# A change to a kernel

A Trainium2 kernel in raw Bass. Each change is traced through the code before it is run; then its result is given, and at the end why.

## The inputs

From the reference program:

~~~python
D_MODEL = 1024
BATCH = 1
SEQ = 256
DEPTH = 1
GRID_W = 64
CTX_LEN = 256
D_MIX = D_MODEL
D_POOL = D_MIX // 2
POOL_WINDOWS = (2, 4, 8, 16)
POOL_GW = D_POOL // len(POOL_WINDOWS)
D_ATTN = D_MIX - D_POOL
NA_HEADS = 8
NA_HEAD_DIM = D_ATTN // NA_HEADS
NA_KH_MAX = 8
NA_KW = 16
D_IN = D_POOL + 3 * D_ATTN
PEER_HEADS = 8
PEER_NKEYS = 128
PEER_N_EXPERTS = PEER_NKEYS * PEER_NKEYS
PEER_TOPK = 16
PEER_DKEY = 256
PEER_TOKEN_BLOCK = 128
N_MOD = 6
EPS = 1e-6
HG_HEADS = 8
HG_DK = 128
HG_DV = 128
HG_WIDTH = HG_HEADS * HG_DK
HG_VWIDTH = HG_HEADS * HG_DV
HG_CHUNK = 64
NSA_HEADS = 16
NSA_KV = 4
NSA_GROUP = NSA_HEADS // NSA_KV
NSA_DH = 64
NSA_WIDTH = NSA_HEADS * NSA_DH
NSA_KVW = NSA_KV * NSA_DH
CMP_LEN = 32
CMP_STRIDE = 16
CMP_HIDDEN = 256
SEL_BLOCK = 64
SEL_TOPK = 16
WINDOW = 512
Q_BLOCK = 64
ROPE_THETA = 500000.0
ROPE_DIM = NSA_DH // 4
D_FF = 4 * D_MODEL
PLE_DIM = 256
NEG = -1e30
N_IN = int(sum(IN_SIZES))
_drawn_inputs = setup_inputs
def setup_inputs(seed=0):
    out = dict(first_inputs(seed))
    for name, value in second_inputs(seed + 1).items():
        if name != "x":
            out[name + "_2"] = value
    return out
def setup_inputs(seed=0):
    import zlib
    import numpy as np
    out = dict(_drawn_inputs(seed))
    spreads = {}
    factors = {'ada_b': 3.403, 'norm1_g': 3.552, 'na_rpb': 8.0, 'cmp_pe_k_2': 8.0, 'norm2_g': 3.219}
    for name, (base, spread) in spreads.items():
        noise = np.random.default_rng([zlib.crc32(name.encode()), seed]).standard_normal(out[name].shape)
        drawn = base * np.exp(spread * noise) if base else spread * noise
        out[name] = jnp.asarray(drawn.astype(out[name].dtype))
    for name, factor in factors.items():
        out[name] = (out[name] * factor).astype(out[name].dtype)
    return out
~~~

## The kernel

This version passes the check below. Parts that the changes do not touch are left out, as marked.

~~~python
from contextlib import ExitStack
import math
import numpy as np
import concourse.bass as bass
from concourse import mybir
P = 128
T = 256
TT = T // P
D = 1024
C = D // P
RING = 4
UNIT = 2048
# ... lines 13 to 17 left out
TOPK = 16
PEER_H = 8
NKEYS = 128
N_EXPERTS = NKEYS * NKEYS
N_BUF = 10
N_BUF1 = 7
MLP_N = 16
SLOTS = PEER_H * TOPK
GROUP = 2
# ... lines 27 to 33 stand in the diff
QUERIES = EARLY_QUERIES + tuple(QUERY_AFTER.values())
KEY_AFTER = {2: (0, 1), **{g + 4: q for g, q in QUERY_AFTER.items()}}
QUERY_TAKEN_AFTER = {0: (0, 1), **{g + 3: q for g, q in QUERY_AFTER.items()}}
KEY_TAKEN_AFTER = {g + 2: q for g, q in KEY_AFTER.items()}
PQ = 6
GATE2_AFTER, X_NAT1_AFTER = 46, 48
CMP = (T - 32) // 16 + 1
HG_H = 8
NSA_H = 16
# ... lines 43 to 53 left out
UNITS = {}
LATE_GATE = {"gb": 0, "w_out2": 1, "mlp": 2, "ple_gate": 3}
_n = 0
for _name, _count in (("ada", 8), ("w_in", 8), ("band", 1), ("w_out", 4), ("wq", 8)):
    UNITS[_name] = _n
    _n += _count - (len(STAY) if _name == "wq" else 0)
QUERY_UNIT = {k: UNITS["wq"] + k - sum(s < k for s in STAY) for k in range(8) if k not in STAY}
for _t in range(TT):
    for _name, _count in (("hq_hf", 8), ("hi_hg", 8), ("nsa", 8), ("vs_vw", 2), ("ga", 4), ("wk1", 2), ("wv1", 2),
                          ("branch_a", 4), ("gb", 4), ("branch_b", 4), ("w_out2", 4),
                          ("ple", 1), ("mlp", 32), ("ple_gate", 4)):
        if _t == 0 and _name == "ple_gate":
            continue
        if _t == 1 and _name in LATE_GATE:
            UNITS["late_gate", LATE_GATE[_name]] = _n
            _n += 1
        UNITS[_name, _t] = _n
        _n += _count
N_UNITS = _n
STAY_AT = (UNITS["w_out"] + 3) // RING
LOOP_FROM = STAY_AT + 1
ADA_ROW = 8
N_ADA = 16
ADA_RING = 3
COLS = {}
_n = 0
for _name, _count in (("ada_b", 48), ("norm1_g", 8), ("norm2_g", 8), ("c", 8), ("c_ctx", 8),
                      ("pool_scale", 4), ("pre_mix", 8), ("pre_mlp", 8), ("lb_logits", 16)):
    COLS[_name] = (_n, _count)
    _n += _count
N_COLS = _n
ROWS = {"final_g": 0, "post_mix": 1, "post_mlp": 2, "ple": 3}
CONST2 = {}
# ... lines 87 to 125 left out
        half = 1 << level
# ... lines 127 to 138 left out
def build(nc, weights, ada_weights, x, ctx_in, cols_in, rows_in, gnorm_in, const1, const2, rpb, pool_w, keys_in, experts,
          gate_w, pe_t, w2_in, p_t, out):
    with ExitStack() as stack:
# ... lines 142 to 145 left out
        ring = [sb(f"ring{s}", [P, UNIT]) for s in range(RING)]
        res = sb("res", [P, TT, D])
        act_t = sb("act_t", [P, C, T])
        cols = sb("cols", [P, N_COLS])
        c1 = sb("c1", [P, 2 * P + GRID + 32])
        mod = sb("mod", [P, 6, C, 2])
        scale_t = sb("scale_t", [P, 3, C])
# ... lines 153 to 178 left out
        ctx_t = a1.take(C, T)
# ... lines 180 to 186 left out
        mix_t = a1.take(C, T)
# ... lines 188 to 196 left out
        silu_c = a1.take(C, 32)
# ... lines 198 to 216 left out
        best = a2.take(TT, P)
        best_i = a2.take(4 * TOPK)
        part_a = a2.take(4 * TOPK)
        part_af = a2.take(4 * TOPK)
        chosen = a2.take(3, 4 * TOPK)
        KEYS_AT = ARENA - HP * NKEYS
        BUF_AT = KEYS_AT - N_BUF * UNIT
        assert a2.at <= BUF_AT and a1.at <= KEYS_AT, (a2.at, a1.at)
# ... lines 225 to 231 stand in the diff
        summed = arena[:, BUF_AT + 5 * UNIT - D:BUF_AT + 5 * UNIT]
        ROW1_BUF = 1 + TURN.index(5)
        row1 = bufs1[ROW1_BUF][:, 0:D]
        diag = sb("diag", [P, 4, P])
        lbt = sb("lbt", [P, 6, C])
        ostat = sb("ostat", [P, 4, 16])
        a3 = Area(KEPT)
        c2 = a3.take(N_CONST2)
        gnorm = a3.take(P)
        gw = a3.take(C, 48)
# ... lines 242 to 254 left out
        class Own:
            def __init__(self, t):
# ... lines 257 to 263 left out
                self.nq = a.take(8, P) if t else act_t[:, :, P:T]
# ... lines 265 to 300 left out
        banks = stack.enter_context(nc.psum_tensor("bank", [P, 8 * 512], F32))
        psum = [banks[:, b * 512:b * 512 + 512] for b in range(8)]
        loaded = [sem(f"unit_loaded{s}") for s in range(RING)]
        passed = [sem(f"unit_passed{s}") for s in range(RING)]
        filled = [sem(f"bank_filled{b}") for b in range(8)]
        emptied = [sem(f"bank_emptied{b}") for b in range(8)]
# ... lines 307 to 315 left out
        stay_loaded = {k: sem(f"query_unit_loaded{k}") for k in STAY}
# ... lines 317 to 321 left out
        weighted_ready = sem("weighted_ready")
# ... lines 323 to 326 left out
        root = sem("root")
# ... lines 328 to 370 left out
        JOB = {}
        bank_of, turn_of = [], []
        ring_at = {}
        LOW, HIGH = (0, 1, 2, 3), (4, 5, 6, 7)
        def jobs(name, n, ring=LOW):
            JOB[name] = len(bank_of)
            for _ in range(n):
                b = ring[ring_at.get(ring, 0) % len(ring)]
                ring_at[ring] = ring_at.get(ring, 0) + 1
                turn_of.append(bank_of.count(b))
                bank_of.append(b)
        def sums(name, n):
            jobs(name, n, HIGH)
        sums("ada01", 1), jobs("ada_row", ADA_ROW), jobs("x_t", 4)
        for k in range(8):
            if k == 2:
                jobs("ctx_t", 4)
            jobs(("w_in", k), 1 if k < 4 else 2)
        for v in range(2, 6):
            sums(f"ada{v}", 1)
        jobs("pool", 2), jobs("pool_y", 2), jobs("gate1", 2)
        MOST = (0, 1, 2, 3, 4, 5)
        LAST = (6, 7)
        def attention_jobs(name, rounds, between=(), ring=MOST):
            for r in range(rounds + 1):
                if r < rounds:
                    for par in range(2):
                        jobs((name, "s", 2 * r + par), 1, ring)
                if r:
                    for par in range(2):
                        jobs((name, "t", 2 * r - 2 + par), 1, ring)
                if r in between:
                    jobs((name, "between", r), 1, ring)
        N_NA = NA_H * TT
        attention_jobs("na", N_NA // 2, ring=(0, 1, 2, 3, 6))
# ... lines 406 to 412 stand in the diff
                jobs(("wq", *QUERY_AFTER[g]), 1)
            if g in KEY_AFTER:
                jobs(("key", *KEY_AFTER[g]), 1)
        jobs(("x_nat", 0), 2, (4, 5)), jobs("peer", 2, (6, 7))
        jobs("gate2", 2, (2, 3)), jobs(("x_nat", 1), 2, (0, 1))
        GB_AT = ((1, 2), (2, 5))
        AT_ROUNDS = (NSA_G, NSA_H // 2)
        AT_FROM = (0, 2 * NSA_G)
        for t in range(TT):
            low, high = (LOW, HIGH) if t else ((2, 3, 4, 5), (6, 7))
            jobs(("u_t", t), 2, low), jobs(("hqf", t), 4, low)
            if t:
                jobs(("h_t", 0), 2, low)
            jobs(("hi_hg", t), 4, low)
            for n in range(8):
                if n % 2 == 0:
                    jobs(("nsa", t, n // 2), 1, low)
                jobs(("level", t, n), 2, low)
            if t:
                jobs("across", 2, low)
            jobs(("vsw", t), 1, low), jobs(("gates", t), 1, low), jobs(("o", t), 2, low), jobs(("ga", t), 2, low)
            jobs(("cmp_row", t), 2, low), jobs(("ya_t", t), 2, low), jobs(("rope", t), 3, low)
            jobs(("cmp_hid", t), 1, low), jobs(("cmp_out", t), 2, low), jobs(("cmp_s", t), 1, low)
            jobs(("branch_a", t), 2, high), jobs(("cmp_t", t), 1, low)
            attention_jobs(("at", t), AT_ROUNDS[t], (0,) * t + GB_AT[t], MOST if t else low)
            jobs(("at_sum", t), NSA_H // 2, LAST), jobs(("branch_b", t), 2, high)
            if t:
                jobs(("late_gate", 1), 1, high)
            jobs(("m_t", t), 2, low), jobs(("w_out2", t), 2, high), jobs(("ple", t), 2, high)
            if t:
                jobs(("late_gate", 2), 1, high)
            jobs(("v_t", t), 2, low), jobs(("up", t), MLP_N, low), jobs(("mlp", t), 2, high)
            if t:
                jobs(("late_gate", 3), 1, high)
                jobs(("h_t", t), 2, low), jobs(("ple_gate", t), 4, high)
# ... lines 448 to 450 left out
        RES_AT = counts(*(("w_out", t) for t in range(TT)),
# ... lines 452 to 454 left out
        ROOT_AT = counts(*((n, t) for n in range(3) for t in range(TT)), *((n, 0) for n in range(3, 7)), (3, 1), (4, 1), (7, 0),
                         *((n, 1) for n in range(5, 8)), (8, 0), (8, 1))
        MERGED_AT = counts(*((name, t) for name in ("mix", "ple") for t in range(TT)))
        def bank(j):
            return psum[bank_of[j]]
        def is_filled(eng, j):
            eng.wait_ge(filled[bank_of[j]], turn_of[j] + 1)
# ... lines 462 to 466 left out
        def key_job(k, t):
            return JOB["key", k, t]
# ... lines 469 to 500 left out
        def _(sp):
            sp.dma_start(cols[:], cols_in).then_inc(cols_loaded, 16)
            sp.dma_start(c1[:], const1).then_inc(c1_loaded, 16)
            def first(s):
                sp.dma_start(ring[s][:], weights[s]).then_inc(loaded[s], 16)
            def again(i, s):
                sp.wait_ge(passed[s], i)
                sp.dma_start(ring[s][:], weights[i * RING + s]).then_inc(loaded[s], 16)
            first(0)
            first(1)
            sp.dma_start(res[:], x.rearrange("(t p) d -> p t d", p=P)).then_inc(x_loaded, 16)
            first(2)
            first(3)
            for s in range(RING):
                again(1, s)
            again(2, 0)
            again(2, 1)
            sp.dma_start(ctx_nat, ctx_in.rearrange("(t p) d -> p t d", p=P)).then_inc(ctx_loaded, 16)
            again(2, 2)
            again(2, 3)
            sp.dma_start(row, rows_in[0:1, :].broadcast_to([P, D])).then_inc(row_loaded, 16)
            def stay(k):
                sp.dma_start(stay_at[k], weights[N_UNITS + STAY.index(k)]).then_inc(stay_loaded[k], 16)
            for i in range(3, LOOP_FROM):
                for s in range(RING):
                    again(i, s)
                if i == STAY_AT:
                    sp.wait_ge(weighted_ready, N_ADA)
                    sp.wait_ge(root, ROOT_AT[1, 1])
                    for k in STAY:
                        stay(k)
            with sp.Fori(LOOP_FROM, N_UNITS // RING) as i:
                for s in range(RING):
                    sp.wait_ge(passed[s], i)
                    sp.dma_start(ring[s][:], weights[bass.ds(i * RING + s, 1)].rearrange("a p n -> (a p) n"))\
                      .then_inc(loaded[s], 16)
            for s in range(N_UNITS % RING):
                sp.wait_ge(passed[s], N_UNITS // RING)
                sp.dma_start(ring[s][:], weights[N_UNITS // RING * RING + s]).then_inc(loaded[s], 16)
            sp.wait_ge(res_ready, RES_AT["ple", 0])
            sp.dma_start(out[0:P, :], res[:, 0, :]).then_inc(stored, 16)
            for k in range(2):
                at = slice(k * 512, k * 512 + 512)
                sp.wait_ge(res_ready, RES_AT["ple", 1] + k)
                sp.dma_start(out[P:2 * P, at], res[:, 1, at]).then_inc(stored, 16)
            sp.wait_ge(stored, 48)
        @block.gpsimd
        def _(pool):
# ... lines 549 to 553 left out
            for a in range(N_ADA):
                if a >= ADA_RING:
                    pool.wait_ge(weighted_ready, a - ADA_RING + 1)
# ... lines 557 to 563 left out
            pool.wait_ge(bias_loaded, 64)
            pool.wait_ge(c1_loaded, 16)
            flat = bias.rearrange("p t h (i c) -> p (t h i) c", c=GRID)
            nc.gpsimd.tensor_tensor(flat, flat, win_mask.unsqueeze(1).broadcast_to([P, 64, GRID]), ALU.add)\
                .then_inc(bias_masked, 1)
            for k in range(SLOTS):
                for c in chunk_at(0, k):
                    pool.wait_ge(expert_ready, c + 1)
                if k == 0:
# ... lines 573 to 578 stand in the diff
                    bufs[k % N_BUF], None, experts,
                    bass.IndirectOffsetOnAxis(expert[:, 0, k:k + 1].bitcast(U32), 0),
                    bounds_check=N_EXPERTS - 1, oob_is_err=False).then_inc(gathered[k % N_BUF], 16)
            pool.wait_ge(expert_ready, len(CHUNKS))
            pool.dma_start(c2, const2).then_inc(const2_loaded, 16)
            pool.dma_start(gnorm, gnorm_in.broadcast_to([P, P])).then_inc(const2_loaded, 16)
            pool.dma_start(gw, gate_w).then_inc(const2_loaded, 16)
            pool.dma_start(pt, p_t).then_inc(const2_loaded, 16)
            pool.dma_start(pe_cols, pe_t).then_inc(const2_loaded, 16)
# ... lines 588 to 591 left out
            for k in range(SLOTS):
                if k == 0:
                    is_filled(pool, JOB["key", 7, 1])
                elif k <= len(TURN):
                    last = TURN[k - 1]
                    pool.wait_ge(freed[last], len(range(last, SLOTS, N_BUF)))
                elif k < N_BUF1:
                    is_filled(pool, JOB["wq", 4, 1])
# ... lines 600 to 606 left out
        def _(pe):
            mm = nc.tensor.matmul
            def unit(u):
                pe.wait_ge(loaded[u % RING], 16 * (u // RING + 1))
                return ring[u % RING]
            def pass_previous(ins, u):
                if u:
                    ins.then_inc(passed[(u - 1) % RING], 1)
# ... lines 615 to 618 left out
            def ada_row_job(k):
                w = unit(UNITS["ada"] + k).rearrange("p (c n) -> p c n", c=C)
                j = JOB["ada_row"] + k
                b = open_job(j)
                for c in range(C):
# ... lines 624 to 626 left out
                    if c == 0:
                        pass_previous(last, UNITS["ada"] + k)
# ... lines 629 to 636 left out
            def sum_weighted(n, b, at, step):
                pe.wait_ge(weighted_ready, n + 1)
# ... lines 639 to 649 left out
            def transposed_job(u, j, src, first=True):
                w = unit(u).rearrange("p (c n) -> p c n", c=C)
                b = open_job(j)
                for m in range(2):
                    for c in range(C):
                        last = mm(b[:, m * T:m * T + T], w[:, c, m * P:m * P + P], src[:, c, :],
                                  start=(c == 0), stop=(c == C - 1))
# ... lines 657 to 659 left out
            def natural_job(u, j, src, first=True):
                w = unit(u).rearrange("p (c n) -> p c n", c=C)
                b = open_job(j)
                for t in range(TT):
                    for c in range(C):
                        last = mm(b[:, t * 256:t * 256 + 256], src[:, c, t * P:t * P + P], w[:, c, :],
                                  start=(c == 0), stop=(c == C - 1))
# ... lines 667 to 669 left out
            def row_units(name, units, n, src, final=True):
                for k in range(4):
                    open_job(JOB[name] + k)
                for k in range(n):
                    w = unit(UNITS[units] + k)
                    for r in range(2):
                        for t in range(TT):
                            for half in range(2):
# ... lines 678 to 681 left out
                                if r == 0 and t == 0 and half == 0:
                                    pass_previous(last, UNITS[units] + k)
# ... lines 684 to 694 left out
            def gate_rows(name, v):
                for k in range(2):
                    b = open_job(JOB[name] + k)
                    for m in range(4):
                        last = mm(b[:, m * P:m * P + P], mod[:, v, 4 * k + m, 0:1].broadcast_to([P, P]), ident,
# ... lines 700 to 735 left out
            for k in range(8):
                u, j = UNITS["w_in"] + k, JOB["w_in", k]
# ... lines 738 to 740 left out
                if k < 2:
                    natural_job(u, j, act_t)
                elif k < 4:
                    transposed_job(u, j, act_t)
                else:
# ... lines 746 to 749 left out
                    job(u, j, act_t)
# ... lines 751 to 758 left out
            band = unit(UNITS["band"]).rearrange("p (s g t) -> p s g t", s=TT, g=4)
            for k in range(2):
                b = open_job(JOB["pool"] + k)
                for m in range(2):
                    g = 2 * k + m
                    for s in range(TT):
                        last = mm(b[:, m * T:m * T + T], px[:, k, s, m * P:m * P + P], band[:, s, g, :],
                                  start=(s == 0), stop=(s == TT - 1))
                        if k == 0 and m == 0 and s == 0:
                            pass_previous(last, UNITS["band"])
# ... lines 769 to 794 left out
            def na_values(r):
                s = JOB["na"] + r
                b = open_job(s)
                for par in range(2):
                    is_emptied(pe, JOB["na", "t", 2 * r + par])
                for m in range(4):
                    v = vx if m < 2 else vc
                    for par in range(2):
                        h, lo = 2 * (r % 4) + par, par * DH
                        last = mm(b[lo:lo + DH, 0:P], v[:, h // 4, m % 2, (h % 4) * DH:(h % 4) * DH + DH],
# ... lines 805 to 810 stand in the diff
                for r in range(2):
                    for half in range(2):
                        j = JOB["w_out"] + 2 * t + half
# ... lines 814 to 823 stand in the diff
                    return
                k = OUT_AT[r]
                if k == 0:
                    for part in range(2):
                        is_emptied(pe, JOB["pool_y"] + part)
                        open_job(JOB["w_out"] + part)
                if k == 2:
                    for part in range(4):
                        is_emptied(pe, JOB["na"] + part)
                out_unit(0, k)
            attention(N_NA // 2, 2, na_scores, na_transposes, na_values, out_between)
            def h2_turn(t):
                pe.wait_ge(hat_ready, HAT_AT[2, t])
                for k in range(2):
                    j = JOB["h2_t", t] + k
                    b = open_job(j)
# ... lines 840 to 845 stand in the diff
            for k in range(2, 4):
                open_job(JOB["w_out"] + k)
            out_unit(1, 0)
            h2_turn(0)
            out_unit(1, 1)
            pe.wait_ge(keys_loaded, 16)
            def query_unit(k):
                if k not in STAY:
                    return unit(QUERY_UNIT[k]).rearrange("p (c n) -> p c n", c=C)
                pe.wait_ge(stay_loaded[k], 16)
                return stay_at[k].rearrange("p (c n) -> p c n", c=C)
            def x_nat_half(t, half):
                j = JOB["x_nat", t] + half
                b = open_job(j)
                for m in range(4):
                    last = nc.tensor.transpose(b[:, m * P:m * P + P], act_t[:, 4 * half + m, t * P:t * P + P], ident)
                last.then_inc(filled[bank_of[j]], 1)
# ... lines 863 to 872 stand in the diff
                b = open_job(j)
                for m in range(2):
                    for c in range(C):
                        last = mm(b[:, m * P:m * P + P], w[:, c, m * P:m * P + P], act_t[:, c, t * P:t * P + P],
                                  start=(c == 0), stop=(c == C - 1))
                        if m == 0 and c == 0:
                            pass_used_up(last)
                last.then_inc(filled[bank_of[j]], 1)
                if t and k not in STAY and k < 7:
                    used_up.append(QUERY_UNIT[k])
            def tile_key(k, t):
                is_emptied(pe, JOB["wq", k, t])
                j = JOB["key", k, t]
                b = open_job(j)
                query = query_home(k, t)
                for z in range(2):
                    last = mm(b[:, z * P:z * P + P], query[:, z, :],
                              keys[:, (2 * k + z) * P:(2 * k + z) * P + P], start=True, stop=True)
                last.then_inc(filled[bank_of[j]], 1)
            for k in range(2):
                is_emptied(pe, JOB["h2_t", 0] + k)
            tile_query(0, 0)
            x_nat_half(0, 0)
            tile_key(0, 0)
# ... lines 897 to 908 stand in the diff
                is_emptied(pe, JOB["h2_t", 1] + k)
            tile_query(0, 1)
            for half in range(2):
                open_job(JOB["peer"] + half)
            for k in range(SLOTS):
                pe.wait_ge(diag_ready, k + 1)
                for half in range(2):
                    j = JOB["peer"] + half
                    last = mm(bank(j), diag[:, k % 4, :], bufs[k % N_BUF][:, D + half * 512:D + half * 512 + 512],
                              start=(k == 0), stop=(k == SLOTS - 1))
                    if half == 0:
                        pass_used_up(last)
# ... lines 921 to 924 left out
                if k % GROUP == GROUP - 1:
                    g = k // GROUP
                    if g in QUERY_AFTER:
                        tile_query(*QUERY_AFTER[g])
# ... lines 929 to 936 left out
            def column_unit(u, b, at, t):
                w = unit(u).rearrange("p (c n) -> p c n", c=C)
                for m in range(2):
                    for c in range(C):
                        last = mm(b[:, at + m * P:at + m * P + P], w[:, c, m * P:m * P + P],
                                  act_t[:, c, t * P:t * P + P], start=(c == 0), stop=(c == C - 1))
# ... lines 943 to 945 left out
            def token_unit(u, b, at, t):
                w = unit(u).rearrange("p (c n) -> p c n", c=C)
                for c in range(C):
                    last = mm(b[:, at:at + 256], act_t[:, c, t * P:t * P + P], w[:, c, :],
                              start=(c == 0), stop=(c == C - 1))
# ... lines 951 to 957 left out
            def tile_rows(name, n, t, chunk):
# ... lines 959 to 961 left out
                for k in range(n):
                    w = unit(UNITS[name, t] + k)
                    for r in range(2):
                        for half in range(2):
                            last = mm(bank(j + half), chunk(2 * k + r), w[:, r * D + half * 512:r * D + half * 512 + 512],
                                      start=(k == 0 and r == 0), stop=(k == n - 1 and r == 1))
                            if r == 0 and half == 0:
                                pass_previous(last, UNITS[name, t] + k)
# ... lines 970 to 982 left out
            def tile_mlp(t, own):
                u0, j0, s0 = UNITS["mlp", t], JOB["up", t], JOB["mlp", t]
# ... lines 985 to 1009 left out
            def late_gate(k):
                j = JOB["late_gate", k]
                token_unit(UNITS["late_gate", k], open_job(j), 0, 0).then_inc(filled[bank_of[j]], 1)
            def second_block(t):
                own, now = own_of[t], slice(t * P, t * P + P)
                of_act = lambda i: act_t[:, i, now]
# ... lines 1016 to 1018 left out
                for k in range(4):
                    unit_pair(column_unit, UNITS["hq_hf", t] + 2 * k, JOB["hqf", t] + k, t)
# ... lines 1021 to 1024 left out
                for k in range(4):
                    unit_pair(token_unit, UNITS["hi_hg", t] + 2 * k, JOB["hi_hg", t] + k, t)
                for n in range(8):
                    j = JOB["nsa", t, n // 2]
                    last = column_unit(UNITS["nsa", t] + n, bank(j) if n % 2 else open_job(j), 256 * (n % 2), t)
# ... lines 1030 to 1054 left out
                unit_pair(token_unit, UNITS["vs_vw", t], JOB["vsw", t], t)
# ... lines 1056 to 1058 left out
                for c in range(C):
                    last = mm(b[:, 0:48], act_t[:, c, now], gw[:, c, :], start=(c == 0), stop=(c == C - 1))
# ... lines 1061 to 1076 left out
                for k in range(2):
                    unit_pair(token_unit, UNITS["ga", t] + 2 * k, JOB["ga", t] + k, t)
                cols, few = own.cols, slice(own.n0, own.n1)
                for kv in range(2):
# ... lines 1081 to 1084 left out
                    for k in range(2):
                        w = unit(UNITS[name, t] + k).rearrange("p (l n) -> p l n", l=8)
                        for l in range(8):
# ... lines 1088 to 1091 left out
                            if l == 0:
                                pass_previous(last, UNITS[name, t] + k)
# ... lines 1094 to 1179 left out
                def gb_pair(r):
                    if t and r == 0:
                        late_gate(0)
                    if r in GB_AT[t]:
                        unit_pair(token_unit, UNITS["gb", t] + 2 * GB_AT[t].index(r), JOB[name, "between", r], t)
# ... lines 1185 to 1200 left out
                if t:
# ... lines 1202 to 1205 left out
                    for k in range(4):
                        j = JOB["ple_gate", t] + k
                        token_unit(UNITS["ple_gate", t] + k, open_job(j), 0, t).then_inc(filled[bank_of[j]], 1)
# ... lines 1209 to 1211 left out
        def _(act):
            fn = nc.scalar.activation
            def square(n, t, src, scratch):
                before = ROOT_AT[n, t] - 1
                act.wait_ge(root, before)
                fn(scratch, src, ACT.Square, accum_out=stat[:, n, 0, t:t + 1]).then_inc(squares, 1)
                act.wait_ge(squares, before + 1)
                fn(stat[:, n, 1, t:t + 1], stat[:, n, 0, t:t + 1], ACT.Sqrt, scale=1.0 / D, bias=eps[:, 0:1])\
                    .then_inc(root, 1)
# ... lines 1221 to 1255 left out
            evacuate_scaled("x_t", act_t, lambda c: scale_t[:, 0, c:c + 1], lambda c: mod[:, 0, c, 0:1])
# ... lines 1257 to 1261 left out
            evacuate_scaled("ctx_t", ctx_t, lambda c: scale_t[:, 1, c:c + 1], lambda c: mod[:, 0, c, 1:2])
# ... lines 1263 to 1307 left out
            def h2_take(t, k):
                j = JOB["h2_t", t] + k
                is_filled(act, j)
                for m in range(4):
                    c = 4 * k + m
                    last = fn(act_t[:, c, t * P:t * P + P], bank(j)[:, m * P:m * P + P], ACT.Identity,
                              scale=scale_t[:, 2, c:c + 1], bias=mod[:, 3, c, 0:1])
                last.then_inc(emptied[bank_of[j]], 1)
            def tile_query(k, t):
                j, n = JOB["wq", k, t], QUERIES.index((k, t))
                if n >= PQ:
                    is_filled(act, key_job(*QUERIES[n - PQ]))
                is_filled(act, j)
                fn(query_home(k, t), bank(j)[:, 0:2 * P].rearrange("p (z n) -> p z n", z=2), ACT.Copy)\
                    .then_inc(emptied[bank_of[j]], 1)
            def tile_key(k, t):
                j = JOB["key", k, t]
                is_filled(act, j)
                fn(score[:, t, k * 256:k * 256 + 256], bank(j)[:, 0:256], ACT.Copy).then_inc(emptied[bank_of[j]], 1)
            act.wait_ge(res_ready, RES_AT["w_out", 0])
# ... lines 1328 to 1330 left out
            h2_take(0, 0)
            def softmax_exp(c):
                t, h, n = CHUNKS[c]
                at = slice(h * TOPK, (h + n) * TOPK)
                act.wait_ge(soft_ready, c + 1)
                fn(soft[:, t, at], soft[:, t, at], ACT.Exp).then_inc(soft_exp, 1)
            tile_query(0, 0)
            tile_key(0, 0)
            tile_query(1, 0)
            tile_key(1, 0)
            softmax_exp(0)
# ... lines 1342 to 1350 stand in the diff
                some = range(g * GROUP, g * GROUP + GROUP)
                at = slice(g * GROUP, g * GROUP + GROUP)
                for c in chunk_at(0, g * GROUP):
                    act.wait_ge(soft_done, c + 1)
                act.wait_ge(dots_ready, GROUP * (g + 1))
                fn(gelus[:, 0, at], dots[:, 0, at], ACT.Gelu).then_inc(gelu_ready, 1)
                act.wait_ge(gelu_ready, g + 1)
                for k in some:
                    fn(factors[:, 0, k:k + 1], gelus[:, 0, k:k + 1], ACT.Copy, scale=soft[:, 0, k:k + 1])\
# ... lines 1360 to 1365 left out
                if g in QUERY_TAKEN_AFTER:
                    tile_query(*QUERY_TAKEN_AFTER[g])
# ... lines 1368 to 1395 left out
            def take_turned(name, t, scale=None):
                j = JOB[name, t]
                is_filled(act, j)
                if scale is None:
                    fn(act_t[:, 0:4, t * P:t * P + P], bank(j).rearrange("p (m n) -> p m n", m=4), ACT.Copy)\
                        .then_inc(emptied[bank_of[j]], 1)
                    return
                for m in range(4):
                    last = fn(act_t[:, m, t * P:t * P + P], bank(j)[:, m * P:m * P + P], ACT.Copy, scale=col(scale, m))
# ... lines 1405 to 1415 left out
            def second_block(t):
# ... lines 1417 to 1609 left out
                if t:
# ... lines 1611 to 1633 left out
                    fn(stat[:, 8, 1, 1:2], ostat[:, 0, 3:4], ACT.Sqrt, scale=1.0 / D, bias=ostat[:, 1, 1:2]).then_inc(root, 1)
# ... lines 1635 to 1638 left out
        def _(dve):
            v = nc.vector
            chain = [0]
            def link(ins):
                chain[0] += 1
                ins.then_inc(dve_chain, 1)
# ... lines 1645 to 1647 left out
            def add_bias(n):
                return v.tensor_tensor(mod[:, n], bank(JOB["ada01"])[:, 16 * n:16 * n + 16].rearrange("p (c z) -> p c z", z=2),
                                       cols[:, COLS["ada_b"][0] + 8 * n:COLS["ada_b"][0] + 8 * n + 8]
                                       .unsqueeze(2).broadcast_to([P, C, 2]), ALU.add)
            def weigh(n):
                a, z = n, 0
                dve.wait_ge(ada_loaded[a % ADA_RING], 16 * (a // ADA_RING + 1))
                w = ada_ring[a % ADA_RING].rearrange("p (c n) -> p c n", c=C)
                dst = weighted[:, n % 4, :]
                link(v.tensor_scalar(dst, w[:, 0, :], silu_c[:, 0, z:z + 1], None, ALU.mult))
                for c in range(1, C):
                    last = v.scalar_tensor_tensor(dst, w[:, c, :], silu_c[:, c, z:z + 1], dst, ALU.mult, ALU.add)
                    if c < C - 1:
                        link(last)
                last.then_inc(weighted_ready, 1)
# ... lines 1663 to 1667 left out
            def adaln_sum(n):
                s = JOB[f"ada{n}"]
                is_filled(dve, s)
                v.tensor_tensor(mod[:, n, :, 0], bank(s)[:, 0:8],
                                cols[:, COLS["ada_b"][0] + 8 * n:COLS["ada_b"][0] + 8 * n + 8], ALU.add)\
                    .then_inc(emptied[bank_of[s]], 1)
                is_emptied(dve, s)
            def inverse_root(n, t):
                dve.wait_ge(root, ROOT_AT[n, t])
# ... lines 1677 to 1689 left out
            def evacuate_scaled(name, dst, scale, shift):
                for k in (1, 3):
                    j = JOB[name] + k
                    is_filled(dve, j)
                    for m in range(2):
                        c = 2 * k + m
                        b = bank(j)[:, m * T:m * T + T]
                        if shift:
                            last = v.tensor_scalar(dst[:, c, :], b, scale(c), shift(c), ALU.mult, ALU.add)
# ... lines 1699 to 1704 left out
            def add_out(t):
                scratch = hat_of_tile[t]
                for half in range(2):
                    j = JOB["w_out"] + 2 * t + half
# ... lines 1709 to 1712 left out
                for half in range(2):
                    is_emptied(dve, JOB["w_out"] + 2 * t + half)
                v.tensor_tensor(res[:, t, :], res[:, t, :], scratch, ALU.add).then_inc(res_ready, 1)
                v.tensor_scalar(scratch, res[:, t, :], inverse_root(2, t), None, ALU.mult).then_inc(hat_ready, 1)
            def add_peer():
                for half in range(2):
# ... lines 1719 to 1721 left out
                    v.tensor_tensor(res[:, 0, at], res[:, 0, at], bank(j), ALU.add).then_inc(emptied[bank_of[j]], 1)
# ... lines 1723 to 1733 left out
            for z in range(2):
                last = v.scalar_tensor_tensor(scale_t[:, z, :], mod[:, 1, :, z], 1.0, colset("norm1_g"), ALU.add, ALU.mult)
            last.then_inc(scale_ready, 1)
            dve.wait_ge(scale_ready, 1)
            evacuate_scaled("x_t", act_t, lambda c: scale_t[:, 0, c:c + 1], lambda c: mod[:, 0, c, 0:1])
            norm(1, ctx_nat, ctx_nat)
            for n in range(16):
                if n == 3:
                    evacuate_scaled("ctx_t", ctx_t, lambda c: scale_t[:, 1, c:c + 1], lambda c: mod[:, 0, c, 1:2])
# ... lines 1743 to 1748 left out
            v.scalar_tensor_tensor(scale_t[:, 2, :], mod[:, 4, :, 0], 1.0, colset("norm2_g"), ALU.add, ALU.mult)\
# ... lines 1750 to 1755 left out
            def na_max(k):
# ... lines 1757 to 1759 left out
                link(v.tensor_tensor(bank(j)[:, 0:T], bank(j)[:, 0:T], bias[:, t, h, :], ALU.add))
# ... lines 1761 to 1772 left out
                if k:
                    na_normalise(k - 1)
            dve.wait_ge(lb_ready, 2)
            link(v.tensor_tensor(lbt[:, 3, :], lbt[:, 1, :], lbt[:, 2, :], ALU.add))
            link(v.reciprocal(lbt[:, 0, :], lbt[:, 3, :]))
            link(v.tensor_tensor(lbt[:, 4, :], lbt[:, 1, :], lbt[:, 0, :], ALU.mult))
            link(v.tensor_scalar(lbt[:, 5, :], lbt[:, 4, :], -1.0, 1.0, ALU.mult, ALU.add))
            for k in range(2):
# ... lines 1781 to 1792 stand in the diff
            def rank(c, step):
                t, h0, n = CHUNKS[c]
                heads = slice(h0 * TOPK, (h0 + n) * TOPK)
                lists = range(2 * h0, 2 * h0 + 2 * n)
                key_of = [score[:, t, k * NKEYS:k * NKEYS + NKEYS] for k in lists]
                rest_of = [rest[:, k * NKEYS:k * NKEYS + NKEYS] for k in range(2 * n)]
                pair = TOPK * TOPK
                cand_of = [cand[:, k * pair:k * pair + pair] for k in range(n)]
# ... lines 1801 to 1812 left out
                elif step < 3:
# ... lines 1814 to 1819 left out
                elif step == 3:
# ... lines 1821 to 1826 left out
                elif step == 4:
                    link(v.tensor_copy(both(top_if), u32(both(top_i))))
                    tv = both(top).rearrange("p (h z k) -> p h z k", z=2, k=TOPK)
                    link(v.tensor_tensor(cand[:, 0:n * pair].rearrange("p (h a b) -> p h a b", h=n, a=TOPK),
                                         tv[:, :, 0, :].unsqueeze(3).broadcast_to(wide),
                                         tv[:, :, 1, :].unsqueeze(2).broadcast_to(wide), ALU.add))
# ... lines 1833 to 1835 left out
                elif step == 5:
# ... lines 1837 to 1841 left out
                elif step == 6:
# ... lines 1843 to 1849 left out
                elif step < 9:
# ... lines 1851 to 1859 left out
                    link(v.tensor_reduce(chosen[:, z, few], pick3, AX.X, ALU.add))
                elif step == 9:
                    link(v.scalar_tensor_tensor(chosen[:, 2, few], chosen[:, 0, few], float(NKEYS), chosen[:, 1, few],
                                                ALU.mult, ALU.add))
# ... lines 1864 to 1866 left out
                else:
                    dve.wait_ge(soft_exp, c + 1)
                    link(v.tensor_reduce(soft_sum[:, 0, 0:n], shares(c), AX.X, ALU.add))
# ... lines 1870 to 1877 left out
            def dot(k):
                dve.wait_ge(gathered[k % N_BUF], 16 * (k // N_BUF + 1))
                key = bufs[k % N_BUF][:, 0:D]
                v.scalar_tensor_tensor(key, key, 1.0, x_nat_at(0), ALU.mult, ALU.mult,
                                       accum_out=dots[:, 0, k:k + 1]).then_inc(dots_ready, 1)
            def second_dot(k):
                dve.wait_ge(gathered1[k % N_BUF1], 16 * (k // N_BUF1 + 1))
                dve.wait_ge(dots_ready, SLOTS + k)
                key = bufs1[k % N_BUF1][:, 0:D]
                v.scalar_tensor_tensor(key, key, 1.0, x_nat_at(1), ALU.mult, ALU.mult,
                                       accum_out=dots[:, 1, k:k + 1]).then_inc(dots_ready, 1)
            def second_value(k):
# ... lines 1890 to 1894 left out
                else:
                    dve.wait_ge(freed1[(k - 1) % N_BUF1], (k - 1) // N_BUF1 + 1)
                    last = v.scalar_tensor_tensor(summed, value, by, summed, ALU.mult, ALU.add)
# ... lines 1898 to 1905 left out
                if t:
                    return
                for _ in range(n):
                    for g in pairs_at(beats[0]):
                        pair_share(g)
                    beats[0] += 1
            for step in range(RANK_STEPS):
                rank(0, step)
            add_out(1)
# ... lines 1915 to 1920 stand in the diff
                for k in range(g * GROUP, g * GROUP + GROUP):
                    dot(k)
                for c, step in ranks_after(g):
                    rank(c, step)
            dve.wait_ge(dots_ready, SLOTS)
            for half in range(2):
                dve.sem_inc(emptied[bank_of[JOB["x_nat", 0] + half]], 1)
            for half in range(2):
                is_filled(dve, JOB["x_nat", 1] + half)
            def take_turned(name, t, scale=None):
                j = JOB[name, t] + 1
                is_filled(dve, j)
                if scale is None:
                    v.tensor_copy(act_t[:, 4:8, t * P:t * P + P], bank(j).rearrange("p (m n) -> p m n", m=4))\
                        .then_inc(emptied[bank_of[j]], 1)
                    return
                for m in range(4):
                    last = v.tensor_scalar(act_t[:, 4 + m, t * P:t * P + P], bank(j)[:, m * P:m * P + P],
# ... lines 1939 to 1945 left out
            def add_normed(n, t, src, r, scratch):
                link(norm_gained(n, r, t, scratch, src))
                v.tensor_tensor(res[:, t, :], res[:, t, :], scratch, ALU.add).then_inc(res_ready, 1)
# ... lines 1949 to 1951 left out
            def level_exponent(own, t, n):
# ... lines 1953 to 1972 left out
                if t == 0:
                    link(v.tensor_tensor(xv[:, :, 0, :], total[0], cv[:, :, 0, :], ALU.subtract))
                    v.tensor_tensor(xv[:, :, 0, :], xv[:, :, 0, :], total[1], ALU.add)
                    v.tensor_tensor(xv[:, :, 1, :], total[1], cv[:, :, 1, :], ALU.subtract).then_inc(level_arg, 1)
                else:
                    v.tensor_copy(xv[:, :, 0, :], cv[:, :, 0, :])
                    v.tensor_tensor(xv[:, :, 1, :], cv[:, :, 1, :], total[0], ALU.add).then_inc(level_arg, 1)
# ... lines 1980 to 2002 left out
            def first_norms(t):
# ... lines 2004 to 2008 left out
                else:
# ... lines 2010 to 2016 left out
                    v.tensor_tensor(res[:, 1, :], res[:, 1, :], summed, ALU.add).then_inc(res_ready, 1)
# ... lines 2018 to 2021 left out
            def second_block(t):
# ... lines 2023 to 2037 left out
                for h in range(HG_H):
                    last = v.tensor_scalar(hk[:, h, :], hk[:, h, :], lbt[:, 5, h:h + 1], lbt[:, 4, h:h + 1],
                                           ALU.mult, ALU.add)
# ... lines 2041 to 2044 left out
                link(v.tensor_scalar(flat(hk), flat(hk), -1.0, 1.0, ALU.mult, ALU.add))
                dve.wait_ge(const2_loaded, 6 * 16)
                beat(t, 2)
                for h in range(HG_H):
                    last = v.tensor_tensor_scan(own.cum[:, h, :], const("scan_keep")[:, 0:P], own.logf[:, h, :], 0.0,
                                                ALU.mult, ALU.add)
# ... lines 2051 to 2073 left out
                link(v.tensor_reduce(ostat[:, 0, some], o3(own.o_sq), AX.X, ALU.add))
                v.tensor_scalar(ostat[:, 1, some], ostat[:, 0, some], 1.0 / P, EPS, ALU.mult, ALU.add).then_inc(ovar, 1)
# ... lines 2076 to 2082 left out
                for kv in range(2):
                    dve.wait_ge(cmp_copied, 2 * t + kv + 1)
                    ci = own.cmp_in[:, kv, :].rearrange("p (l n) -> p l n", l=16)
                    v.tensor_tensor(ci, ci, pe_cols[:, kv, :].unsqueeze(2).broadcast_to([P, 16, 32]), ALU.add)\
# ... lines 2087 to 2091 left out
                for k in range(3):
# ... lines 2093 to 2099 left out
                    link(v.tensor_tensor(dst, dst, own.rope_tmp, ALU.add))
# ... lines 2101 to 2111 left out
                add = const("cmp_add")[:, t * CMP:t * CMP + CMP].unsqueeze(1).broadcast_to(wide)
# ... lines 2113 to 2115 left out
                v.tensor_tensor(s3, bank(j)[:, 0:NSA_H * CMP].rearrange("p (h n) -> p h n", h=NSA_H), add, ALU.add)\
# ... lines 2117 to 2119 left out
                v.tensor_tensor(s3, s3, st[0].unsqueeze(2).broadcast_to(wide), ALU.add).then_inc(cmp_arg, 1)
                beat(t)
                dve.wait_ge(cmp_exp, t + 1)
                link(v.tensor_reduce(st[1], s3, AX.X, ALU.add))
# ... lines 2124 to 2137 left out
                def at_max(k):
# ... lines 2139 to 2142 left out
                    link(v.tensor_tensor(last_keys, last_keys, const("causal").unsqueeze(1).broadcast_to([P, per, P]), ALU.add))
# ... lines 2144 to 2172 left out
                v.tensor_tensor(own.ga, own.ga, own.gb, ALU.add).then_inc(merged_ready, 1)
# ... lines 2174 to 2200 left out
                link(v.tensor_reduce(ostat[:, 1, 0:1], ostat[:, 0, 0:3], AX.X, ALU.add))
                v.tensor_scalar(ostat[:, 1, 1:2], ostat[:, 1, 0:1], 1.0 / D, EPS, ALU.mult, ALU.add).then_inc(rest_ready, 1)
                inverse = inverse_root(8, t)
                for k in range(2):
                    at = slice(k * 512, k * 512 + 512)
                    link(v.scalar_tensor_tensor(own.hat[:, at], own.ple[:, at], inverse, row[:, at], ALU.mult, ALU.mult))
                    v.tensor_tensor(res[:, t, at], res[:, t, at], own.hat[:, at], ALU.add).then_inc(res_ready, 1)
# ... lines 2208 to 2210 left out
def column_units(w):
    return [w[:, n:n + 256].reshape(C, P, 256).transpose(1, 0, 2).reshape(P, UNIT) for n in range(0, w.shape[1], 256)]
# ... lines 2213 to 2221 left out
def kernel(**inputs):
# ... lines 2223 to 2236 left out
    stages = {
        "ada": ada_units[:ADA_ROW], "w_in": column_units(a["w_in"][0]),
        "band": [band], "w_out": row_units_of(a["w_out"][0]),
        "wq": column_units(a["peer_wq"][0]),
# ... lines 2241 to 2255 left out
    weights = _np.empty((N_UNITS + len(STAY), P, UNIT), _np.float32)
    for i, k in enumerate(STAY):
        weights[N_UNITS + i] = stages["wq"][k]
    stages["wq"] = [unit for k, unit in enumerate(stages["wq"]) if k not in STAY]
    for name, first_unit in UNITS.items():
# ... lines 2261 to 2273 left out
    data = {
# ... lines 2275 to 2280 left out
        "gate_w": part("gate", 48).reshape(C, P, 48).transpose(1, 0, 2),
# ... lines 2282 to 2294 left out
~~~

## The check

Each version is built for the chip and then run in the instruction-level simulator with its race detector on. The run must end, and the outputs must be finite and agree with the reference within bounds. A version can fail by a data race, a semaphore race, a deadlock, NaN or inf, wrong values, a read of memory that it has not written, or a refusal by the build. The simulator fills memory that was never written with NaN and refuses most reads of bytes that still belong to an earlier tile.

## Change 1, to the kernel above

~~~diff
--- before.py
+++ after.py
@@ -27,7 +27,7 @@
 CHUNKS = ((0, 0, 1), (0, 1, 1), (0, 2, 2), (0, 4, 2), (0, 6, 2), (1, 0, 4), (1, 4, 4))
 RANK_FROM = {1: (-1, 3), 2: (4, 2), 3: (15, 1), 4: (25, 1), 5: (35, 1), 6: (45, 1)}
 RANK_STEPS = 10
-STAY = (4,)
+STAY = (0, 1, 4)
 EARLY_QUERIES = ((0, 0), (1, 0), (2, 0), (3, 0), (0, 1))
 QUERY_AFTER = {1: (1, 1), 4: (4, 0), 8: (5, 0), 12: (2, 1), 15: (6, 0), 18: (7, 0),
                22: (3, 1), 26: (4, 1), 30: (5, 1), 34: (6, 1), 38: (7, 1)}
@@ -225,7 +225,8 @@
         keys = arena[:, KEYS_AT:ARENA]
         bufs = [arena[:, BUF_AT + n * UNIT:BUF_AT + n * UNIT + UNIT] for n in range(N_BUF)]
         flat_junk = junk.rearrange("p t d -> p (t d)")
-        stay_at = {4: flat_junk}
+        stay_at = {0: bufs[8], 1: bufs[9], 4: flat_junk}
+        STAY_BUF = {8: (0, 1), 9: (1, 1)}
         TURN = (8, 9, 5, 6, 7)
         bufs1 = [keys] + [bufs[n] for n in TURN] + [flat_junk]
         assert len(bufs1) == N_BUF1
@@ -406,7 +407,7 @@
         jobs("na", N_NA // 2, (7,))
         jobs("w_out", 2, (4, 5)), jobs("w_out_second", 2, (6, 7))
         jobs(("h2_t", 0), 2), jobs(("wq", 0, 0), 1), jobs(("key", 0, 0), 1), jobs(("wq", 1, 0), 1)
-        jobs(("key", 1, 0), 1), jobs(("wq", 2, 0), 1), jobs(("h2_t", 1), 2), jobs(("wq", 3, 0), 1)
+        jobs(("key", 1, 0), 1), jobs(("wq", 2, 0), 1), jobs(("wq", 3, 0), 1), jobs(("h2_t", 1), 2)
         jobs(("key", 2, 0), 1), jobs(("key", 3, 0), 1), jobs(("wq", 0, 1), 1)
         for g in range(SLOTS // GROUP):
             if g in QUERY_AFTER:
@@ -573,6 +574,8 @@
                     is_filled(pool, JOB["w_out"] + 3)
                 if k == 4:
                     pool.wait_ge(res_ready, RES_AT["w_out", 1])
+                if k in STAY_BUF:
+                    is_filled(pool, JOB["wq", *STAY_BUF[k]])
                 if k >= N_BUF:
                     pool.wait_ge(freed[k % N_BUF], k // N_BUF)
                 pool.indirect_dma_start(
@@ -805,6 +808,10 @@
                                   na_pt[:, (2 * r + par) % 4, m * P:m * P + P], start=(m == 0), stop=(m == 3),
                                   skip_group_check=True)
                 last.then_inc(filled[bank_of[s]], 1)
+            used_up = []
+            def pass_used_up(ins):
+                if used_up:
+                    ins.then_inc(passed[used_up.pop() % RING], 1)
             def out_unit(t, k):
                 u = UNITS["w_out"] + k
                 w = unit(u)
@@ -814,10 +821,14 @@
                         last = mm(bank(j), mix_t[:, 2 * k + r, t * P:t * P + P],
                                   w[:, r * D + half * 512:r * D + half * 512 + 512],
                                   start=(k == 0 and r == 0), stop=(k == 3 and r == 1))
-                        if r == 0 and half == 0 and (t == 0) == (k == 0):
+                        if r == 0 and half == 0 and t == 0 and k == 0:
                             pass_previous(last, u)
+                        elif r == 0 and half == 0:
+                            pass_used_up(last)
                         if k == 3 and r == 1:
                             last.then_inc(filled[bank_of[j]], 1)
+                if t:
+                    used_up.append(u)
             OUT_AT = {1: 0, 3: 1, 6: 2, 7: 3}
             def out_between(r):
                 if r not in OUT_AT:
@@ -840,6 +851,8 @@
                     for m in range(4):
                         at = (4 * k + m) * P
                         last = nc.tensor.transpose(b[:, m * P:m * P + P], hat_of_tile[t][:, at:at + P], ident)
+                        if m == 0:
+                            pass_used_up(last)
                     last.then_inc(filled[bank_of[j]], 1)
             for k in range(N_NA // 2):
                 is_emptied(pe, JOB["na"] + k)
@@ -863,10 +876,6 @@
             def x_nat(t):
                 x_nat_half(t, 0)
                 x_nat_half(t, 1)
-            used_up = []
-            def pass_used_up(ins):
-                if used_up:
-                    ins.then_inc(passed[used_up.pop() % RING], 1)
             def tile_query(k, t):
                 j = JOB["wq", k, t]
                 w = query_unit(k)
@@ -897,12 +906,11 @@
             out_unit(1, 2)
             tile_query(1, 0)
             out_unit(1, 3)
-            used_up.append(UNITS["w_out"] + 3)
             tile_key(1, 0)
             x_nat_half(0, 1)
             tile_query(2, 0)
+            tile_query(3, 0)
             h2_turn(1)
-            tile_query(3, 0)
             tile_key(2, 0)
             tile_key(3, 0)
             for k in range(2):
@@ -1342,9 +1350,8 @@
             act.wait_ge(res_ready, RES_AT["w_out", 1])
             square(2, 1, res[:, 1, :], aside)
             tile_query(2, 0)
+            tile_query(3, 0)
             h2_take(1, 0)
-            h2_take(1, 1)
-            tile_query(3, 0)
             tile_key(2, 0)
             tile_key(3, 0)
             for g in range(SLOTS // GROUP):
@@ -1781,12 +1788,14 @@
                 is_emptied(dve, JOB["gate1"] + k)
             add_out(0)
             dve.wait_ge(scale_ready, 2)
-            j = JOB["h2_t", 0] + 1
-            is_filled(dve, j)
-            for c in range(4, C):
-                last = v.tensor_scalar(act_t[:, c, 0:P], bank(j)[:, (c - 4) * P:(c - 4) * P + P],
-                                       scale_t[:, 2, c:c + 1], mod[:, 3, c, 0:1], ALU.mult, ALU.add)
-            last.then_inc(emptied[bank_of[j]], 1)
+            def h2_take(t):
+                j = JOB["h2_t", t] + 1
+                is_filled(dve, j)
+                for c in range(4, C):
+                    last = v.tensor_scalar(act_t[:, c, t * P:t * P + P], bank(j)[:, (c - 4) * P:(c - 4) * P + P],
+                                           scale_t[:, 2, c:c + 1], mod[:, 3, c, 0:1], ALU.mult, ALU.add)
+                last.then_inc(emptied[bank_of[j]], 1)
+            h2_take(0)
             u32 = lambda ap: ap.bitcast(U32)
             def eights(ap, z, lists):
                 return [ap[:, k * TOPK + 8 * z:k * TOPK + 8 * z + 8] for k in lists]
@@ -1915,6 +1924,7 @@
             rank(0, RANK_STEPS)
             for c, step in ranks_after(-1):
                 rank(c, step)
+            h2_take(1)
             for half in range(2):
                 is_filled(dve, JOB["x_nat", 0] + half)
             for g in range(SLOTS // GROUP):
~~~

### Trace

1. Hunks in order.
   - `STAY = (0, 1, 4)`: query units 0 and 1 leave the weight ring. `UNITS`, `QUERY_UNIT`, `N_UNITS` and `stay_loaded` shift.
   - `stay_at` places units 0 and 1 in `bufs[8]` and `bufs[9]`; `STAY_BUF` is new.
   - Job table: `("wq", 3, 0)` moves ahead of `("h2_t", 1)`, which changes their banks.
   - gpsimd: gathers 8 and 9 wait on the fills of `JOB["wq", 0, 1]` and `JOB["wq", 1, 1]`.
   - PE: `used_up` and `pass_used_up` move up. `out_unit` with t=1 no longer passes the previous unit; it appends its own unit, to be passed later.
   - PE: `h2_turn` calls `pass_used_up` on the first transpose of each half.
   - PE: the old definition and the explicit append go away, and `tile_query(3, 0)` precedes `h2_turn(1)`.
   - ACT: `tile_query(3, 0)` precedes `h2_take(1, 0)`; `h2_take(1, 1)` is removed.
   - DVE: `h2_take(t)` becomes a function, and `h2_take(1)` runs before the `x_nat` fill waits.

2. Unit numbers. `ada` takes 0-7, `w_in` 8-15, `band` 16, `w_out` 17-20, and `wq` starts at 21. With three staying, `wq` now advances the count by 8 - 3 = 5. `QUERY_UNIT` gives k=2: 21+2-2 = 21; k=3: 22; k=5: 21+5-3 = 23; k=6: 24; k=7: 25. The next stage starts at 26, so the numbering has no hole. `STAY_AT = (17 + 3) // 4 = 5` and `LOOP_FROM = 6`. The host array has `N_UNITS + len(STAY)` rows, filled in `STAY` order, and SP reads `weights[N_UNITS + STAY.index(k)]`: the rows match.

3. When does SP issue the stay loads? The loop is `for i in range(3, LOOP_FROM)`, so i = 3, 4, 5. At i = 5 it runs `again(5, 0)` to `again(5, 3)`, each with `sp.wait_ge(passed[s], i)`, and only then the `weighted_ready` and `root` waits and `stay(0)`, `stay(1)`, `stay(4)`. The needed counts are passed[0] >= 5 (units 0, 4, 8, 12, 16), passed[1] >= 5 (last is 17), passed[2] >= 5 (2, 6, 10, 14, 18) and passed[3] >= 5 (3, 7, 11, 15, 19). So all three stay loads stand behind the release of units 18 and 19, that is, of `w_out` units 1 and 2.

4. Who releases units up to 16? `pass_previous` increments `passed[(u - 1) % RING]`. The band stage passes 15, and `out_unit(0, 0)` meets `r == 0 and half == 0 and t == 0 and k == 0` and passes 16. For `out_unit(0, 1..3)` the new `elif` runs `pass_used_up` on an empty list, since `if t: used_up.append(u)` adds nothing for tile 0. The counts after tile 0 are therefore passed[0] = 5, passed[1] = 4, passed[2] = 4, passed[3] = 4. Some calls of the earlier helpers are left out, but one pass per unit is the scheme that the ring count requires.

5. The tile 1 trips on PE, in program order.
   - `out_unit(1, 0)`: `pass_used_up` finds the list empty; afterwards the list is [17].
   - `h2_turn(0)`: at k=0, m=0 it pops 17, giving passed[1] = 5. At k=1 the list is empty.
   - `out_unit(1, 1)`: `pass_used_up` finds the list empty, because 17 was already popped; afterwards the list is [18].
   - `pe.wait_ge(keys_loaded, 16)`, then `is_emptied(pe, JOB["h2_t", 0] + k)`: no pass.
   - `tile_query(0, 0)`: next.

   SP meanwhile gets through `again(5, 0)` and `again(5, 1)`, and stands at `again(5, 2)` with passed[2] = 4.

6. Does `tile_query(0, 0)` release unit 18 before it needs anything from SP? Its first working line is `w = query_unit(k)`. With k=0 now in `STAY`, the branch skips the ring and executes `pe.wait_ge(stay_loaded[k], 16)`. The pop of 18 sits inside the matmul loop, `if m == 0 and c == 0: pass_used_up(last)`, on an instruction after that wait in the PE stream. So PE waits for `stay_loaded[0]` while holding the release of unit 18.

7. Closing the cycle. `stay_loaded[0]` is incremented only by `sp.dma_start(stay_at[k], ...)` in `stay(0)`. SP reaches it after `again(5, 2)`, which needs passed[2] = 5, and after `again(5, 3)`, which needs passed[3] = 5. Unit 18 is released by the first matmul of `tile_query(0, 0)`; unit 19 is appended by `out_unit(1, 2)` and released by `tile_query(1, 0)`, later still. Both lie behind the PE wait. PE waits on SP and SP waits on PE, and each stream runs its waits in order.

8. Could another instruction feed slot 2? The increments to `passed` printed are those of `pass_previous` and `pass_used_up`, both attached to PE matmuls or transposes. The remaining ones (`tile_rows`, the attention stages) come after `tile_query(0, 0)` in the PE stream or concern earlier units already counted. Lines around the first `unit` helpers are left out, but a second pass of some earlier slot-2 unit would overwrite a ring slot still in use, so it is not to be assumed.

   For comparison, the earlier form had `tile_query(0, 0)` read ring unit 21 in slot 1, behind passed[1] = 5 (unit 17), which `out_unit(1, 1)` passed directly. Only unit 4, whose first use `tile_query(4, 0)` stands at `QUERY_AFTER[4]`, used the stay path, long after 18 and 19 were passed. Moving units 0 and 1 to that path removed the slack.

9. Remaining places.
   - Bank order: PE now issues wq 2, wq 3, then h2_t 1, and the table lists the same order; ACT takes `tile_query(2, 0)`, `tile_query(3, 0)`, then `h2_take(1, 0)`. These agree.
   - DVE takes bank `JOB["h2_t", 1] + 1` once, and ACT no longer does, so `emptied` gets one increment. The operands are a PSUM input with [P, 1] scalars into SBUF, the form already used for tile 0.
   - The gathers into `bufs[8]` and `bufs[9]` wait for the fills of `wq 0, 1` and `wq 1, 1`, the last readers of the stayed units. A matmul's increment fires at its completion, as the Trainium skill's PSUM page says, so that reuse is ordered.
   - Whether an early-arena tensor still occupies the bytes of `bufs[8]` and `bufs[9]` when `stay` writes depends on area lines that are left out. Those writes are never issued, so this cannot come first.

10. Weighing. The cycle of steps 5 to 7 involves no timing: every schedule brings PE to `stay_loaded[0]` with unit 18 unreleased and SP to `passed[2] >= 5` with a count of 4. The possible overlap at `bufs[8]` and `bufs[9]` lies behind it and is uncertain. Forecast: the run stops with PE in `tile_query(0, 0)` and SP in `again(5, 2)`, each waiting for the other, and the other engines stall behind them.

Verdict before the run: it deadlocks (chance of passing: 3 in 100).

### Result

The version deadlocked.

~~~text
DeadlockException: Deadlock detected!
simulate(): machine quiescent with 23 timeline(s) still parked — deadlock:
  core 0 I-197: parked on SemWait { wait: SyncWait { sync_type: semaphore, id: 187, ant_name: Some("expert_ready"), wait_mode: sem_ge_imm, wait_value: Some(1), wait_reg: None }, receive_overhead_ns: 8 }
  core 0 I-1989: parked on SemWait { wait: SyncWait { sync_type: semaphore, id: 135, ant_name: Some("query_unit_loaded0"), wait_mode: sem_ge_imm, wait_value: Some(16), wait_reg: None }, receive_overhead_ns: 12 }
  core 0 I-5895: parked on SemWait { wait: SyncWait { sync_type: semaphore, id: 108, ant_name: Some("bank_filled0"), wait_mode: sem_ge_imm, wait_value: Some(17), wait_reg: None }, receive_overhead_ns: 8 }
  core 0 I-8245: parked on SemWait { wait: SyncWait { sync_type: semaphore, id: 117, ant_name: Some("bank_emptied1"), wait_mode: sem_ge_imm, wait_value: Some(17), wait_reg: None }, receive_overhead_ns: 7 }
[cut]
~~~

## Trying a fix

Steps 5 to 7 already found this. The message's I-1989, parked on "query_unit_loaded0" for 16, is PE in `tile_query(0, 0)`; the wait for "expert_ready" 1 is Pool before gather 0. The cut part prints no SP line. Units 0 and 1 must be loaded before `again(5, 2)`.

~~~diff
--- before.py
+++ after.py
@@ -525,9 +525,13 @@
             for i in range(3, LOOP_FROM):
                 for s in range(RING):
+                    if i == STAY_AT and s == UNITS["w_out"] % RING + 1:
+                        sp.wait_ge(weighted_ready, N_ADA)
+                        sp.wait_ge(root, ROOT_AT[1, 1])
+                        is_filled(sp, JOB["h2_t", 0] + 1)
+                        for k in STAY[:2]:
+                            stay(k)
                     again(i, s)
                 if i == STAY_AT:
-                    sp.wait_ge(weighted_ready, N_ADA)
-                    sp.wait_ge(root, ROOT_AT[1, 1])
-                    for k in STAY:
+                    for k in STAY[2:]:
                         stay(k)
             with sp.Fori(LOOP_FROM, N_UNITS // RING) as i:
~~~

Unit 17 and both `h2_t` fills precede `tile_query(0, 0)` on PE, so `stay(0)` and `stay(1)` no longer need units 18 or 19. Query units 21, 22 and 23 then follow the releases of 17, 18 and 19, with no new cycle. The fill wait orders the loads after tile 0's attention and `hat_of_tile[0]`. The remaining risk is a left-out tensor of tile 1, such as `mix_t` or the gate row, in `bufs[8]` or `bufs[9]`; passing is somewhat likelier than failing. Chance of passing: 62 in 100.

The patched version passed the check.

The run confirms that loading units 0 and 1 ahead of `again(5, 2)` removes the cycle (not run on a chip). The patch cures the fault and keeps all three staying units. Both loads also wait for the second `("h2_t", 0)` fill. The refills behind them, `again(5, 2)` and `again(5, 3)`, need units 18 and 19, which PE releases only after that fill in any case. The try's "Units 0 and 1 must be loaded before `again(5, 2)`" holds for unit 0; unit 1's load has to precede `again(5, 3)`.

## Why change 1 failed

The deciding rule comes from the code: a release placed after a wait in one queue cannot feed that wait. In the earlier kernel only unit 4 stayed; `tile_query(0, 0)` read ring unit 21, and 17 to 19 were passed directly by `out_unit(1, k)`.

A chip would hang too (not run): the Trainium skill's page on debugging hangs lists unsatisfiable semaphore waits as a cause.

The trace in hindsight. The forecast was right, and steps 5 to 7 decided it. The message confirms PE's place; SP's place from step 10 is not in the printed part. What the cut part holds is not known, so the try's "The cut part prints no SP line" has no support; only the printed lines can be said to lack one.

Steps 4 and 8 rested partly on left-out calls of the pass helpers, and the printed wait agrees with them. The overlap doubt of step 9 at `bufs[8]` and `bufs[9]` stayed open there. The patched version writes the same buffers, behind the added fill wait, and met no objection in the simulator. That settles neither the chip nor the same writes without that wait.

To carry over. When a change moves an early load onto a separate path queued behind ring refills, list the ring releases those refills need and check that none of them stands behind the consumer's wait for that load, especially when the same change defers the releases.
